# A change to a kernel

A Trainium2 kernel in raw Bass. Each change is traced through the code before it is run; then its result is given, and at the end why.

## The inputs

From the reference program:

~~~python
D_MODEL = 2048
BATCH = 1
SEQ = 256
DEPTH = 1
DEC_BATCH = 8
DEC_SEQ = 1
PAST_LEN = 2048
PAGE_SIZE = 128
A_GROUPS = 8
A_GROUP_DIM = D_MODEL // 16
A_WIDTH = A_GROUPS * A_GROUP_DIM
CHUNK = 128
B_HEADS = 8
B_HEAD_K = 128
B_HEAD_V = D_MODEL // 16
B_KW = B_HEADS * B_HEAD_K
B_VW = B_HEADS * B_HEAD_V
HGRN_CHUNK = 64
N_EXPERTS = 16
N_EXPERT_GROUPS = 4
EXPERTS_PER_GROUP = N_EXPERTS // N_EXPERT_GROUPS
TOP_K = 2
D_FF = D_MODEL // 2
ALPHA = (2.0 * DEPTH) ** 0.25
BETA = (8.0 * DEPTH) ** -0.25
LN_EPS = 1e-5
IN_COLS = 2 * A_WIDTH + 2 * B_KW + 2 * B_VW + 2 * D_MODEL
kernel_name = "hybrid_sgu_hgrn2_grouped_moe_deepnorm_step"
_drawn_inputs = setup_inputs
def setup_inputs(seed: int = 0) -> dict:
    key = jax.random.key(seed)
    ks = jax.random.split(key, 24)
    f32 = jnp.float32
    def nrm(k, shape, scale):
        return scale * jax.random.normal(k, shape, f32)
    return {
        "x_prompt": nrm(ks[0], (BATCH, SEQ, D_MODEL), 1.0),
        "x_sample": nrm(ks[1], (DEC_BATCH, DEC_SEQ, D_MODEL), 1.0),
        "state_hgrn": nrm(ks[2], (DEPTH, DEC_BATCH, B_HEADS, B_HEAD_K, B_HEAD_V), 0.5),
        "w_in": nrm(ks[3], (DEPTH, D_MODEL, IN_COLS), D_MODEL ** -0.5),
        "sgu_ln_g": 1.0 + nrm(ks[4], (DEPTH, A_WIDTH), 0.02),
        "sgu_ln_b": nrm(ks[5], (DEPTH, A_WIDTH), 0.02),
        "w_s": nrm(ks[6], (DEPTH, A_GROUPS, CHUNK, CHUNK), CHUNK ** -0.5),
        "b_s": 1.0 + nrm(ks[7], (DEPTH, A_GROUPS, CHUNK), 0.1),
        "lb_logits": nrm(ks[8], (DEPTH, B_KW), 0.5),
        "hgrn_norm_g": 1.0 + nrm(ks[9], (DEPTH, B_VW), 0.02),
        "w_out_a": nrm(ks[10], (DEPTH, A_WIDTH, D_MODEL), BETA * A_WIDTH ** -0.5),
        "w_out_b": nrm(ks[11], (DEPTH, B_VW, D_MODEL), BETA * B_VW ** -0.5),
        "w_o": nrm(ks[12], (DEPTH, D_MODEL, D_MODEL), BETA * D_MODEL ** -0.5),
        "ln1_g": 1.0 + nrm(ks[13], (DEPTH, D_MODEL), 0.02),
        "ln1_b": nrm(ks[14], (DEPTH, D_MODEL), 0.02),
        "router_w": nrm(ks[15], (D_MODEL, N_EXPERTS), D_MODEL ** -0.5),
        "router_b": nrm(ks[16], (N_EXPERTS,), 0.01),
        "w_gate": nrm(ks[17], (DEPTH, N_EXPERTS, D_MODEL, D_FF), D_MODEL ** -0.5),
        "w_up": nrm(ks[18], (DEPTH, N_EXPERTS, D_MODEL, D_FF), D_MODEL ** -0.5),
        "w_down": nrm(ks[19], (DEPTH, N_EXPERTS, D_FF, D_MODEL), BETA * D_FF ** -0.5),
        "ln2_g": 1.0 + nrm(ks[20], (DEPTH, D_MODEL), 0.02),
        "ln2_b": nrm(ks[21], (DEPTH, D_MODEL), 0.02),
    }
def setup_inputs(seed=0):
    import zlib
    import numpy as np
    out = dict(_drawn_inputs(seed))
    spreads = {}
    factors = {'sgu_ln_g': 22.142,
     'sgu_ln_b': 21.312,
     'hgrn_norm_g': 23.339,
     'ln2_g': 23.55,
     'ln2_b': 22.71,
     'router_b': 2.805,
     'b_s': 4.107}
    for name, (base, spread) in spreads.items():
        noise = np.random.default_rng([zlib.crc32(name.encode()), seed]).standard_normal(out[name].shape)
        drawn = base * np.exp(spread * noise) if base else spread * noise
        out[name] = __import__('jax').numpy.asarray(drawn.astype(out[name].dtype))
    for name, factor in factors.items():
        out[name] = (out[name] * factor).astype(out[name].dtype)
    return out
~~~

## The kernel

This version passes the check below. Parts that the changes do not touch are left out, as marked.

~~~python
from contextlib import ExitStack
import numpy as np
import concourse.bass as bass
from concourse import mybir
F32 = mybir.dt.float32
F32R = mybir.dt.float32r
I32 = mybir.dt.int32
ALU = mybir.AluOpType
ACT = mybir.ActivationFunctionType
AX = mybir.AxisListType
P = 128
D = 2048
NP_ = 256
NS = 8
T = NP_ + NS
KD = D // P
H = 8
W = H * P
FF = D // 2
E = 16
# ... lines 21 to 24 left out
NOVP = NOV // 2
NPAIR = E // 2
# ... lines 27 to 33 left out
N_IN = 80
# ... lines 35 to 38 left out
UNITS = 24
W_FREE = 8
LEVELS = 8
N_SC = 9
# ... lines 43 to 55 left out
def build(nc, x_t, w_in, ws_t, w00, b_s, lng, lnb, lbl, normg, state, woa, wob, wo, ln1g, ln1b, rw, rb,
          wg, wu, wd, ln2g, ln2b, y, st_p, st_s, v_s):
    with ExitStack() as ctx:
        def sem(name):
            return ctx.enter_context(nc.semaphore(name))
# ... lines 61 to 70 left out
        low, low_b = place("ring_low", [P, 4, SLOT])
        low_end, _ = place("low_end", [P, 2 * HT - SLOT])
        high, high_b = place("ring_high", [P, 4, SLOT])
        xt, xt_b = place("xt", [P, KD, T])
        reg_uv, uv_b = place("reg_uv", [P, 3 * HT])
        reg_pk, pk_b = place("reg_pk", [P, 2 * HT])
# ... lines 77 to 82 stand in the diff
        w_lo = parts("w_lo", [P, 4, QW], low_b)
        w_hi01 = parts("w_hi01", [P, 2, QW], low_b + 4 * 4 * QW)
        w_hi2 = parts("w_hi2", [P, QW], high_b + 4 * 13312)
        w_hi = [w_hi01[:, 0, :], w_hi01[:, 1, :], w_hi2[:, :]]
        w_early = [parts(f"w_early{a}", [P, QW], qg_b + 4 * a * HT) for a in range(2)]
        def hi_of(q):
# ... lines 89 to 146 left out
        ln2p = high[:, 0, :].rearrange("p (a c) -> p a c", c=D)
        ln2q = high[:, 1, 0:1024].rearrange("p (a c) -> p a c", c=512)
        acc = reg_qg[:, 0:2 * D].rearrange("p (a c) -> p a c", c=D)
        xtf = xt[:, :, :].rearrange("p k t -> p (k t)")
        hid = xtf[:, 0:512]
        hid_out = hid.rearrange("s (b w f) -> s b w f", b=2, w=2)
        def by_two(bank):
            return bank.rearrange("s (b f w) -> s b w f", b=2, w=2)
        hidt = xtf[:, 512:1024].rearrange("p (j f s) -> p j f s", j=4, f=2)
        ob = xtf[:, 1024:1024 + D]
        acc_s = xtf[:, 1024 + D:1536 + D]
        pick_t = xtf[:, 1536 + D:1536 + D + 2 * P + 32]
        ident, _ = place("ident", [P, P])
        ones, _ = place("ones", [P, P])
        before = reg_qg[:, 2 * D:2 * D + P]
# ... lines 162 to 164 left out
        def take(n):
            a = at[0]
            at[0] += n
            return small[:, a:a + n]
        eps = take(1)
        lbw = take(4 * H).rearrange("p (a h) -> p a h", h=H)
        omlb = take(H)
        ngain = take(H)
        w00b = take(H)
# ... lines 174 to 180 stand in the diff
        ecol = take(E)
        b64 = take(4)
        valid = take(3)
        fqk = take(3 * H * NS).rearrange("p (a h b) -> p a h b", a=3, b=NS)
        wt_at = fqk.rearrange("p a h b -> p (a h b)")[:, 0:3 * NITEM].rearrange("p (a i) -> p a i", i=NITEM)
        sel_at = take(3 * NITEM).rearrange("p (a i) -> p a i", i=NITEM)
        plan = take(1 + NOV).bitcast(I32)
# ... lines 188 to 209 left out
        more, number, which, wtmp = (rtake(4 * E).rearrange("p (e b) -> p e b", b=4) for _ in range(4))
# ... lines 211 to 223 left out
        psum = [ctx.enter_context(nc.psum_tensor(f"bank{b}", [P, 512], F32)) for b in range(8)]
        x_in = [sem(f"x_in{q}") for q in range(4)]; side_in = sem("side_in"); par_in = sem("par_in"); ws_ready = sem("ws_ready"); ln1_in = sem("ln1_in"); router_in = sem("router_in")
        landed = [sem(f"landed{s}") for s in range(8)]
        w_used = sem("w_used")
        first_in = [sem(f"first_in{c}") for c in range(4)]; first_hi = sem("first_hi"); first_lo = sem("first_lo")
        raw_in = [sem(f"raw_in{s}") for s in range(4)]; hi_ready = sem("hi_ready"); lo_ready = sem("lo_ready")
        xh_ready = sem("xh_ready"); xl_ready = sem("xl_ready"); yh_ready = sem("yh_ready"); yl_ready = sem("yl_ready")
        m_sum = sem("m_sum"); mh_ready = sem("mh_ready"); ml_ready = sem("ml_ready"); x_again_in = sem("x_again_in")
        consts = sem("consts"); warm = sem("warm"); pool_chain = sem("pool_chain")
        gemm = sem("gemm"); act_evac = sem("act_evac"); dve_evac = sem("dve_evac")
        lb_exp = sem("lb_exp"); lb_sub = sem("lb_sub")
        f_ready = sem("f_ready"); logf = sem("logf"); k_ready = sem("k_ready")
        i_tr = sem("i_tr"); i_ev = sem("i_ev"); v_tr = sem("v_tr"); v_ev = sem("v_ev")
        lvl_exp = sem("lvl_exp"); lvl_z = sem("lvl_z"); lvl_mm = sem("lvl_mm"); lvl_cp = sem("lvl_cp"); lvl_up = sem("lvl_up")
        kf_tr = sem("kf_tr"); kf_ev = sem("kf_ev"); st_mm = sem("st_mm"); st_ev = sem("st_ev")
        ks_tr = sem("ks_tr"); ks_ev = sem("ks_ev"); s0_in = [sem(f"s0_in{a}") for a in range(4)]
        s_vd = sem("s_vd"); s_mm = sem("s_mm"); s_new = sem("s_new"); s_o = sem("s_o"); s_out = [sem(f"s_out{a}") for a in range(4)]
        o_mm = sem("o_mm"); o_ev = sem("o_ev"); vs_tr = sem("vs_tr"); sgu_mm = sem("sgu_mm"); sgu_ev = sem("sgu_ev")
        v_ln = sem("v_ln"); v_ln_var = sem("v_ln_var"); v_std = sem("v_std")
        o_sq = sem("o_sq"); n_mm = sem("n_mm"); n_std = sem("n_std"); yb_ready = sem("yb_ready")
        upper_free = sem("upper_free"); outs = sem("outs"); vs_out = sem("vs_out")
        h_tr = sem("h_tr"); h_ev = sem("h_ev"); l_var = sem("l_var"); l_std = sem("l_std"); l_inv = sem("l_inv"); l_shift = sem("l_shift"); x1_ready = sem("x1_ready"); res_mm = sem("res_mm"); res_ev = sem("res_ev")
        rw_ready = sem("rw_ready"); sums_mm = sem("sums_mm"); sums_ready = sem("sums_ready"); raw_mm = sem("raw_mm"); raw_ev = sem("raw_ev"); lg_mm = sem("lg_mm"); r_max = sem("r_max"); r_exp = sem("r_exp")
        sel_ready = sem("sel_ready"); rank_mm = sem("rank_mm"); count_mm = sem("count_mm"); plan_ready = sem("plan_ready")
        picked = sem("picked"); g_mm = sem("g_mm"); g_ev = sem("g_ev")
# ... lines 249 to 255 stand in the diff
        LEVEL_AT = [I0 + 4, V0 + 1, V0 + 5, V0 + 10, V0 + 15, V0 + 18, V0 + 21, V0 + 24]
        KFIN_AT, STATE_AT = GA0 + 2, GA0 + 4
        SAMPLE_AT = STATE_AT + 1
        O_AT = SAMPLE_AT + H + 1
        SGU_AT = O_AT + 4
        NORM_AT = SGU_AT + 4
# ... lines 262 to 265 left out
        def _(sp):
            for c in range(4):
                col = TILE_COL[0] * P
                sp.dma_start(first_raw[:, 4 * c:4 * c + 4, :], w_in[4 * P * c:4 * P * (c + 1), col:col + FIRST * P].rearrange("(k p) n -> p k n", p=P)).then_inc(first_in[c], 16)
            for q in range(FIRST, QUANTA):
                if q >= FIRST + 2:
                    sp.wait_ge(gemm, max(FIRST, tiles_done(q - 4)))
                if q < N_IN:
                    col = TILE_COL[q] * P
                    src, kk = w_in[:, col:col + P], KD
                elif q < N_IN + Q_OUT:
                    j = (q - N_IN) // 2
                    src, kk = (woa, wob)[(q - N_IN) % 2][:, 2 * P * j:2 * P * (j + 1)], H
                else:
                    j = q - N_IN - Q_OUT
                    src, kk = wo[:, P * j:P * (j + 1)], KD
                sp.dma_start(raw_of(q).rearrange("p (k n) -> p k n", k=kk),
# ... lines 283 to 289 stand in the diff
                            m = 12 * a + 4 * part + q
# ... lines 291 to 300 stand in the diff
                with sp.Fori(0, pairs) as j:
                    e0 = sp.value_load(plan[0:1, bass.ds(j * 2 + 1, 1)], min_val=0, max_val=E - 1)
                    e1 = sp.value_load(plan[0:1, bass.ds(j * 2 + 2, 1)], min_val=0, max_val=E - 1)
                    expert_pair(j + NPAIR, (e0, e1))
            sp.wait_ge(w_used, pairs * UNITS + ((NPAIR - 1) * UNITS + W_FREE + 19))
            for a, par in enumerate((ln2g, ln2b)):
                sp.dma_start(ln2p[:, a, :], par.partition_broadcast(P)).then_inc(ln2_in, 16)
# ... lines 308 to 322 stand in the diff
            def link(ins):
                n[0] += 1
                ins.then_inc(pool_chain, 1)
                pool.wait_ge(pool_chain, n[0])
            with nc.allow_non_contiguous_dma("small parameters"):
                pool.dma_start(lbw[:, 0, :], lbl).then_inc(par_in, 16)
                pool.dma_start(ngain, normg).then_inc(par_in, 16)
                pool.dma_start(w00b, w00.partition_broadcast(P)).then_inc(par_in, 16)
            link(pool.memset(ident[:, :], 0.0))
            link(pool.affine_select(out=ident[:, :], in_=ident[:, :], compare_op=ALU.not_equal, fill=1.0, base=0,
                                    pattern=[[-1, P]], channel_multiplier=1))
            pool.memset(eps, EPS)
# ... lines 335 to 364 left out
            for h in range(H):
# ... lines 366 to 376 left out
                if h == 4:
                    pool.wait_ge(v_ln, 3)
                    pool.dma_start(v_s, vtm[0:NS, 2, :]).then_inc(vs_out, 16)
# ... lines 380 to 403 left out
            pool.nop().then_inc(quarter_ready, 1)
# ... lines 405 to 409 left out
        def _(pe):
# ... lines 411 to 586 left out
            for r in range(Q_OUT):
# ... lines 588 to 591 left out
                for f in range(2):
                    cols = slice(P * f, P * f + P)
# ... lines 594 to 613 left out
            for j in range(KD):
# ... lines 615 to 620 left out
                if j == 0:
                    pe.wait_ge(gemm, N_IN + N_OUT)
                    pe.sem_inc(w_used, 5)
# ... lines 624 to 661 left out
            def unit(i, m):
                pe.wait_ge(landed[slot_of(m)], i * 48 + 16 * (m // 8 + 1))
                return ring_slot(slot_of(m))
            def gate_or_up(i, a, part, q):
                wt = unit(i, 12 * a + 4 * part + q).rearrange("p (k n) -> p k n", k=4)
# ... lines 667 to 671 left out
                mm.then_inc(w_used, 1)
            def residual(c):
# ... lines 674 to 677 left out
                for a in range(2):
                    rows = slice(32 * a, 32 * a + KD)
                    for j in range(4):
                        row = 32 * a + 4 * c + j
# ... lines 682 to 696 left out
            def pick_transposed(i, first=False):
                pe.wait_ge(weighted, i + 1)
                if not first:
                    pe.wait_ge(sc_ev, i * N_SC)
                for tt in range(3):
                    m = P if tt < 2 else 32
                    mm = pe.transpose(psum[7][:, P * tt:P * tt + m], pick[0:m, tt, :, :].rearrange("p a s -> p (a s)"), ident[0:m, 0:m])
                mm.then_inc(pick_tr, 1)
            def down(i, a, gathered_next=True):
                pe.wait_ge(hid_ready, i * 2 + (a + 1))
                if a == 0 and not gathered_next:
                    pe.wait_ge(res_ev, 4)
                if a and gathered_next:
                    pe.wait_ge(g_ev, i * 4 + 10)
                for j in range(4):
                    mm = pe.transpose(psum[6][:, P * j:P * (j + 1)], hid[:, P * j:P * (j + 1)], ident[:, :])
                mm.then_inc(hid_tr, 1)
                pe.wait_ge(hid_ev, i * 2 + (a + 1))
                pe.wait_ge(ob_act, i * 2 + (a + 1))
                pe.wait_ge(ob_dve, i * 2 + (a + 1))
                for q in range(4):
                    wt = unit(i, 12 * a + 8 + q).rearrange("p (k n) -> p k n", k=2)
                    for kk in range(2):
                        k = 2 * q + kk
                        for nn in range(4):
# ... lines 722 to 727 stand in the diff
                pe.wait_ge(pick_ev, i + 1)
                for nn in range(4):
                    mm = pe.matmul(psum[6][32 * nn:32 * nn + 32, :], pick_t[:, 2 * P:2 * P + 32], ob[:, 512 * nn:512 * nn + 512], start=True, stop=True)
                mm.then_inc(sc_mm, 1)
                for b in range(1, N_SC):
                    tt, nn = divmod(b - 1, 4)
                    if b > 1:
                        pe.wait_ge(sc_ev, i * N_SC + (b - 1))
                    pe.matmul(psum[6 + b % 2][:, :], pick_t[:, P * tt:P * tt + P], ob[:, 512 * nn:512 * nn + 512], start=True, stop=True).then_inc(sc_mm, 1)
            def pair(i, first=False, last=False):
                expert(i, 0, not first, last)
# ... lines 739 to 748 stand in the diff
                pair(i)
            pair(NPAIR - 1, last=True)
            pe.wait_ge(plan_ready, 1)
            pairs = pe.value_load(plan[0:1, 0:1], min_val=0, max_val=NOVP)
            with pe.If(pairs > 0):
                gather(NPAIR)
                with pe.Fori(0, pairs) as j:
                    pair(j + NPAIR)
            pe.wait_ge(quarter_ready, 1)
            for n in range(2):
                pe.wait_ge(s_part, n + 1)
                pe.matmul(psum[n][:, 0:1], quarter, mv[:, 2, n:n + 1], start=True, stop=True).then_inc(s_avg, 1)
        @block.scalar
        def _(act):
# ... lines 763 to 768 left out
            def hi_part(q):
                if q < QUANTA:
# ... lines 771 to 774 left out
                    act.copy(hi_of(q), raw_of(q)).then_inc(hi_ready, 1)
            for c in range(4):
                act.dma_start(raw_x[:, 4 * c:4 * c + 4, :], x_t[4 * P * c:4 * P * (c + 1), :].rearrange("(k p) t -> p k t", p=P)).then_inc(x_in[c], 16)
            for c in range(4):
                act.wait_ge(x_in[c], 16)
                act.copy(x_hi[:, 4 * c:4 * c + 4, :], raw_x[:, 4 * c:4 * c + 4, :]).then_inc(xh_ready, 1)
                act.wait_ge(first_in[c], 16)
                for q in range(FIRST):
                    act.copy(chunk(hi_of(q), c), chunk_of(first_raw, q, c)).then_inc(first_hi, 1)
# ... lines 784 to 798 left out
            for n in range(N_IN):
                name, j = evac_of[n]
                act.wait_ge(gemm, n + 1)
                src = psum[n % 4][:, 0:T]
                if name == "f":
                    act.activation(pcum[:, j, :], src, ACT.Sigmoid)
                    act.activation(kf[:, j, :], src, ACT.Sigmoid, scale=-1.0).then_inc(act_evac, 1)
                else:
# ... lines 807 to 818 left out
                    act.activation(dest[name][:, j, :], src, func[name]).then_inc(act_evac, 1)
# ... lines 820 to 836 left out
                if n == LEVEL_AT[3] + 1:
                    for tt in range(3):
                        m = P if tt < 2 else NS
                        act.wait_ge(v_ln_var, tt + 1)
                        act.activation(mv[0:m, tt, 2:3], mv[0:m, tt, 1:2], ACT.Sqrt, bias=eps[0:m, :]).then_inc(v_std, 1)
# ... lines 842 to 844 left out
                if n == NORM_AT:
                    for h in range(H):
                        act.wait_ge(n_mm, h + 1)
                        act.activation(ostd[:, h, :], psum[4 + h % 4][:, 0:T], ACT.Sqrt, bias=eps, scale=1.0 / P).then_inc(n_std, 1)
                if n == Y_AT:
                    act.wait_ge(upper_free, 1)
                    for br, src in ((0, u), (1, qf)):
                        act.copy(y_parts[:, br, 0, :, :], src).then_inc(yh_ready, 1)
            for r in range(Q_OUT):
                if r + 3 < Q_OUT + 2:
                    hi_part(N_IN + r + 3)
                if r % 2 == 1:
                    act.wait_ge(m_sum, r // 2 + 1)
                    act.copy(m_hi[:, r - 1:r + 1, :], gb[:, r - 1:r + 1, :]).then_inc(mh_ready, 1)
            for j in range(KD):
                hi_part(N_IN + Q_OUT + j + 2)
            act.activation(spare[:, 0:1], eps, ACT.Sqrt)
            act.wait_ge(raw_mm, 1)
            act.copy(lg_fm, psum[7][0:E, 0:T]).then_inc(raw_ev, 1)
            act.wait_ge(l_var, 1)
            act.activation(mv[:, :, 2], mv[:, :, 1], ACT.Sqrt, bias=eps).then_inc(l_std, 1)
            act.activation(spare[:, 1:2], eps, ACT.Exp)
# ... lines 867 to 869 left out
            for r in range(4):
                for tt in range(3):
                    m = P if tt < 2 else NS
                    out = x1[0:m, tt, 512 * r:512 * r + 512]
                    bias, scale = nm[0:m, tt:tt + 1], mv[0:m, tt, 3:4]
                    if r < 3:
                        act.activation(out, out, ACT.Identity, bias=bias, scale=scale).then_inc(x1_ready, 1)
# ... lines 877 to 906 stand in the diff
            def link(ins):
                chain[0] += 1
                ins.then_inc(dve_chain, 1)
                dve.wait_ge(dve_chain, chain[0])
            def lo_to(q_end):
                while lo_next[0] <= min(q_end, QUANTA - 1):
                    q = lo_next[0]
                    dve.wait_ge(hi_ready, q + 1 - FIRST)
                    dve.tensor_tensor(lo_of(q), raw_of(q), hi_of(q).bitcast(F32), ALU.subtract).then_inc(lo_ready, 1)
# ... lines 916 to 919 left out
            for c in range(4):
                part = slice(4 * c, 4 * c + 4)
                dve.wait_ge(xh_ready, c + 1)
                dve.tensor_tensor(x_lo[:, part, :], raw_x[:, part, :], x_hi[:, part, :].bitcast(F32), ALU.subtract).then_inc(xl_ready, 1)
                for q in range(FIRST):
                    dve.wait_ge(first_hi, FIRST * c + q + 1)
                    dve.tensor_tensor(chunk_of(lo_first, q, c), chunk_of(first_raw, q, c), chunk(hi_of(q), c).bitcast(F32), ALU.subtract).then_inc(first_lo, 1)
# ... lines 927 to 929 left out
            dve.tensor_tensor(lbw[:, 1, :], lbw[:, 0, :], lbw[:, 0, :], ALU.subtract).then_inc(lb_sub, 1)
# ... lines 931 to 935 left out
            for h in range(H):
# ... lines 937 to 939 left out
                ins = dve.tensor_scalar(kf[:, h, :], kf[:, h, :], omlb[:, h:h + 1], None, ALU.mult)
# ... lines 941 to 963 left out
            def decay(lv, n):
# ... lines 965 to 970 left out
                dve.tensor_tensor(halves(pcum, h, 1), halves(pcum, h, 1), total(pcum, h, 0), ALU.add).then_inc(lvl_up, 1)
# ... lines 972 to 991 left out
            for tt in range(3):
                m = P if tt < 2 else NS
                row = vtm[0:m, tt, :]
                for j in range(2):
                    ins = dve.bn_stats(stat[0:m, tt, j, :], row[:, 512 * j:512 * j + 512])
                link(ins)
                dve.bn_aggr(mv[0:m, tt, 0:2], stat[0:m, tt, 0:2, :].rearrange("p n s -> p (n s)")).then_inc(v_ln_var, 1)
                dve.wait_ge(v_ln_var, tt + 1)
            level_done(3, LEVEL_AT[3])
            for tt in range(3):
                lo_to(U0 - 2 + tt)
                m = P if tt < 2 else NS
                row = vtm[0:m, tt, :]
# ... lines 1005 to 1022 left out
            for r in range(2):
                ins = dve.tensor_copy(scum[:, 4 * r:4 * r + 4, 0:P], psum[4 + r][:, :].rearrange("p (h v) -> p h v", v=P))
            ins.then_inc(st_ev, 1)
            dve.wait_ge(ks_tr, 1)
            for r in range(2):
                ins = dve.tensor_copy(ks_rows[0:NS, 512 * r:512 * r + 512], psum[6 + r][0:NS, :])
            ins.then_inc(ks_ev, 1)
            for h in range(H):
# ... lines 1031 to 1039 left out
                for r in range(2):
                    ins = dve.tensor_tensor(s0b[a][:, 4 * r:4 * r + 4, :], s0b[a][:, 4 * r:4 * r + 4, :],
# ... lines 1042 to 1064 left out
            for h in range(H):
                ins = dve.scalar_tensor_tensor(out=qf[:, h, :], in0=qf[:, h, :], scalar=ngain[:, h:h + 1], in1=gf[:, h, :],
                                               op0=ALU.mult, op1=ALU.mult)
            for r in range(4):
# ... lines 1069 to 1071 left out
                ins = dve.reciprocal(ostd[:, two, :], ostd[:, two, :])
# ... lines 1073 to 1092 left out
            for r in range(Q_OUT):
                if r == SUMS_AT:
                    dve.wait_ge(router_in, 16 * 4)
                    for a, out in enumerate((rwg, rwb)):
                        ins = dve.tensor_tensor(out, rw_fm, ln1_fm[:, a, :].unsqueeze(2).broadcast_to([P, KD, E]), ALU.mult)
                    ins.then_inc(rw_ready, 1)
                if r == SUMS_AT + 2:
                    dve.wait_ge(sums_mm, 1)
                    for a, out in enumerate((wsum, bsum)):
                        ins = dve.tensor_reduce(out.unsqueeze(2), psum[7][:, KD * E * a:KD * E * (a + 1)].rearrange("p (k e) -> p e k", e=E), AX.X, ALU.add)
                    link(ins)
                    dve.tensor_tensor(bsum, bsum, rbw, ALU.add).then_inc(sums_ready, 1)
                for f in range(2):
# ... lines 1106 to 1108 left out
                    if r % 2 == 0:
                        ins = dve.tensor_tensor(ga[:, j, :], ga[:, j, :], psum[n % 4][:, 0:T], ALU.mult)
# ... lines 1111 to 1126 left out
            def last_stats(half):
                for tt in range(3):
                    m = P if tt < 2 else NS
                    dve.wait_ge(h_tr, 9 + 3 * half + tt + 1)
                    ins = dve.bn_stats(stat[0:m, tt, 3 + half, :], psum[4 + tt][0:m, 256 * half:256 * half + 256])
                return ins
            for j in range(KD):
# ... lines 1134 to 1141 left out
                dve.scalar_tensor_tensor(out=xt[:, j, :], in0=xt[:, j, :], scalar=ALPHA, in1=psum[n % 4][:, 0:T],
                                         op0=ALU.mult, op1=ALU.add).then_inc(dve_evac, 1)
# ... lines 1144 to 1150 left out
            for tt in range(3):
                m = P if tt < 2 else NS
                ins = dve.bn_aggr(mv[0:m, tt, 0:2], stat[0:m, tt, :, :].rearrange("p n s -> p (n s)"))
            ins.then_inc(l_var, 1)
            dve.wait_ge(l_std, 1)
            dve.reciprocal(mv[:, :, 3], mv[:, :, 2]).then_inc(l_inv, 1)
# ... lines 1157 to 1160 left out
            for tt in range(3):
                ins = dve.scalar_tensor_tensor(out=logit[:, tt, :], in0=wsum, scalar=nm[:, tt:tt + 1], in1=bsum, op0=ALU.mult, op1=ALU.add)
            link(ins)
            dve.wait_ge(lg_mm, 1)
            for tt in range(3):
                m = P if tt < 2 else NS
                ins = dve.scalar_tensor_tensor(out=logit[0:m, tt, :], in0=psum[0][0:m, E * tt:E * (tt + 1)], scalar=mv[0:m, tt, 3:4],
# ... lines 1168 to 1170 left out
            dve.tensor_tensor(logit, logit, r1[:, :, 0:1].broadcast_to([P, 3, E]), ALU.subtract).then_inc(r_max, 1)
# ... lines 1172 to 1199 left out
            def take_gathered(p):
                for r in range(4):
                    dve.wait_ge(g_mm, p * 4 + (r + 1))
                    for k in range(4 * r, 4 * r + 4):
                        ins = dve.tensor_scalar(xg[:, k, :], psum[7 - r % 2][:, P * (k % 4):P * (k % 4) + P], gain_fm[:, 0, k:k + 1], gain_fm[:, 1, k:k + 1],
                                                ALU.mult, ALU.add)
                    ins.then_inc(g_ev, 1)
            dve.sem_inc(ob_dve, 1)
# ... lines 1208 to 1222 left out
            def further_block(j):
                link(dve.tensor_scalar(which, number, float(j), None, ALU.is_equal))
                link(dve.tensor_tensor(which, which, more, ALU.mult))
                link(dve.tensor_reduce(of_block, which, AX.X, ALU.add))
                for tt in range(3):
                    link(dve.tensor_tensor(wtmp, sel_at[:, tt, 0:E].unsqueeze(2).broadcast_to([P, E, 4]), b64.unsqueeze(1).broadcast_to([P, E, 4]), ALU.subtract))
                    link(dve.tensor_tensor(wtmp, wtmp, which, ALU.mult))
                    link(dve.tensor_reduce(r1[:, tt, 0:1], wtmp, AX.XY, ALU.add))
                dve.tensor_copy(sel_at[:, :, E + j:E + j + 1], r1[:, :, 0:1])
                link(dve.tensor_tensor(comb, wt_at[:, :, 0:E], of_block.unsqueeze(1).broadcast_to([P, 3, E]), ALU.mult))
                dve.tensor_reduce(wt_at[:, :, E + j:E + j + 1], comb, AX.X, ALU.add)
                link(dve.tensor_tensor(of_block, of_block, ecol, ALU.mult))
                link(dve.tensor_reduce(planf[:, 1 + j:2 + j], of_block, AX.X, ALU.add))
            def plan_end():
                link(dve.tensor_reduce(planf[:, 0:1], nmore, AX.X, ALU.add))
                link(dve.tensor_scalar(evens, ecol[:, 0:NOVP], 2.0, None, ALU.mult))
                link(dve.tensor_tensor(evens, planf[:, 0:1].broadcast_to([P, NOVP]), evens, ALU.is_gt))
                link(dve.tensor_reduce(planf[:, 0:1], evens, AX.X, ALU.add))
                dve.tensor_copy(plan, planf).then_inc(plan_ready, 1)
# ... lines 1242 to 1249 stand in the diff
                dve.tensor_copy(ob[64 * a:64 * a + 64, 1024:1536], psum[5][0:64, :])
                dve.tensor_copy(ob[64 * a:64 * a + 64, 1536:2048], psum[5][64:128, :]).then_inc(ob_dve, 1)
            def add_scattered(i):
                dve.wait_ge(sc_mm, i * N_SC + 1)
                dve.tensor_tensor(acc_s, acc_s, psum[6][:, :], ALU.add).then_inc(sc_ev, 1)
                for b in range(1, N_SC):
                    tt, nn = divmod(b - 1, 4)
                    part = acc[:, tt, 512 * nn:512 * nn + 512]
                    dve.wait_ge(sc_mm, i * N_SC + (b + 1))
                    dve.tensor_tensor(part, part, psum[6 + b % 2][:, :], ALU.add).then_inc(sc_ev, 1)
# ... lines 1260 to 1262 left out
            def residual(c):
                gain, bias = psum[2 + 2 * (c % 2)], psum[3 + 2 * (c % 2)]
                quad = slice(32 * c, 32 * c + 32)
                first = slice(0, 32)
                dve.wait_ge(res_mm, c + 1)
                for tt in range(2):
                    part = acc[:, tt, 512 * c:512 * c + 512]
                    dve.scalar_tensor_tensor(out=part1[:, tt, :], in0=natural(tt, slice(0, P), c), scalar=ALPHA, in1=gain[:, :], op0=ALU.mult, op1=ALU.mult)
                    dve.scalar_tensor_tensor(out=part, in0=bias[:, :], scalar=ALPHA, in1=part, op0=ALU.mult, op1=ALU.add)
                dve.scalar_tensor_tensor(out=part1[quad, 2, :], in0=natural(2, first, c), scalar=ALPHA, in1=gain[first, :], op0=ALU.mult, op1=ALU.mult)
                dve.scalar_tensor_tensor(out=acc_s[quad, :], in0=bias[quad, :], scalar=ALPHA, in1=acc_s[quad, :], op0=ALU.mult, op1=ALU.add).then_inc(res_ev, 1)
                dve.wait_ge(res_ev, c + 1)
                for tt in range(2):
                    part = acc[:, tt, 512 * c:512 * c + 512]
                    dve.tensor_tensor(part, part, part1[:, tt, :], ALU.add)
                link(dve.tensor_tensor(acc_s[quad, :], acc_s[quad, :], part1[quad, 2, :], ALU.add))
            def pair(i, last=False):
                weigh(i)
                if last:
                    for c in range(4):
                        residual(c)
                hidden(i, 0)
# ... lines 1285 to 1295 stand in the diff
            choose_next(0)
            for j in range(1, 5):
                further_block(j)
            result(0, 0)
            for j in range(5, NOV):
                further_block(j)
            plan_end()
            hidden(0, 1)
            take_gathered(1)
            result(0, 1)
            add_scattered(0)
            with dve.Fori(1, NPAIR - 1) as i:
                pair(i)
            pair(NPAIR - 1, last=True)
            dve.wait_ge(plan_ready, 1)
            pairs = dve.value_load(plan[0:1, 0:1], min_val=0, max_val=NOVP)
            with dve.If(pairs > 0):
                choose(NPAIR)
# ... lines 1314 to 1358 stand in the diff
    from concourse.bass_utils import run_bass_kernel_spmd as run
    a = {k: np.asarray(v) for k, v in inputs.items()}
    f32 = {
        "x_t": np.concatenate([a["x_prompt"][0], a["x_sample"][:, 0]]).T,
        "w_in": a["w_in"][0],
# ... lines 1364 to 1387 left out
~~~

## The check

Each version is built for the chip and then run in the instruction-level simulator with its race detector on. The run must end, and the outputs must be finite and agree with the reference within bounds. A version can fail by a data race, a semaphore race, a deadlock, NaN or inf, wrong values, a read of memory that it has not written, or a refusal by the build. The simulator fills memory that was never written with NaN and refuses most reads of bytes that still belong to an earlier tile.

## Change 1, to the kernel above

~~~diff
--- before.py
+++ after.py
@@ -77,6 +77,8 @@
         reg_qg, qg_b = place("reg_qg", [P, 2 * HT])
         def ring_slot(s):
             return low[:, s, :] if s < 4 else high[:, s - 4, :]
+        def by_block(slot):
+            return slot.rearrange("p (k n) -> p k n", k=8)
         def slot_of(m):
             return (m + 3) % 8
         raw_w = low[:, 0:2, :].rearrange("p s (h w) -> p (s h) w", w=QW)
@@ -174,7 +176,7 @@
         stat = take(90).rearrange("p (a n s) -> p a n s", a=3, s=6)
         mv = take(3 * 4).rearrange("p (a s) -> p a s", s=4)
         nm = take(3)
-        spare = take(2)
+        spare = take(3)
         iota_far = take(CAP)
         iota_i = take(CAP).bitcast(I32)
         order = take(EG * EG).rearrange("p (e f) -> p e f", f=EG)
@@ -249,7 +251,7 @@
         silu = sem("silu"); hid_ready = sem("hid_ready"); hid_tr = sem("hid_tr"); hid_ev = sem("hid_ev")
         ob_act = sem("ob_act"); ob_dve = sem("ob_dve"); weighted = sem("weighted"); pick_tr = sem("pick_tr"); pick_ev = sem("pick_ev")
         sc_mm = sem("sc_mm"); sc_ev = sem("sc_ev")
-        ln2_in = sem("ln2_in"); ln2q_in = sem("ln2q_in"); quarter_ready = sem("quarter_ready"); s_part = sem("s_part"); s_avg = sem("s_avg"); y_shift = sem("y_shift"); y_norm = sem("y_norm"); y_ready = sem("y_ready"); ys_ready = sem("ys_ready"); y_out = sem("y_out")
+        ln2_in = sem("ln2_in"); ln2q_in = sem("ln2q_in"); quarter_ready = sem("quarter_ready"); s_part = sem("s_part"); s_avg = sem("s_avg"); y_shift = sem("y_shift"); lob_act = sem("lob_act"); lob_dve = sem("lob_dve"); acc_new = sem("acc_new"); y_mul = sem("y_mul"); again = sem("again"); y_ready = sem("y_ready"); ys_ready = sem("ys_ready"); y_out = sem("y_out")
         zeroed = sem("zeroed"); dve_chain = sem("dve_chain")
         I0, V0, U0, GA0, GB0 = (start_of(s) for s in ("i", "v", "u", "ga", "gb"))
         DIAG_AT, I_TR_AT, V_TR_AT = I0 + 1, (I0 + 5, V0), (V0 + 4, V0 + 8)
@@ -283,7 +285,7 @@
                              src.rearrange("(k p) n -> p k n", p=P)).then_inc(raw_in[q % 4], 16)
                 if q == N_IN + 8:
                     sp.dma_start(xt[:, :, :], x_t.rearrange("(k p) t -> p k t", p=P)).then_inc(x_again_in, 16)
-            def expert_pair(i, experts):
+            def expert_pair(i, experts, last=False):
                 for a in range(2):
                     for part, wt in enumerate((wg, wu, wd)):
                         for q in range(4):
@@ -291,10 +293,15 @@
                             s = slot_of(m)
                             sp.wait_ge(w_used, i * UNITS + (W_FREE + m - 7))
                             rows = (FF if part == 2 else D) // 4
-                            src = wt[experts[a], q * rows:(q + 1) * rows, :].rearrange("(p k) n -> p (k n)", p=P)
-                            sp.dma_start(ring_slot(s), src).then_inc(landed[s], 16)
-            with sp.Fori(0, NPAIR) as i:
+                            if last and m >= UNITS - 4:
+                                src = wt[experts[a], :, 512 * q:512 * q + 512].rearrange("(k p) n -> p k n", p=P)
+                                sp.dma_start(by_block(ring_slot(s)), src).then_inc(landed[s], 16)
+                            else:
+                                src = wt[experts[a], q * rows:(q + 1) * rows, :].rearrange("(p k) n -> p (k n)", p=P)
+                                sp.dma_start(ring_slot(s), src).then_inc(landed[s], 16)
+            with sp.Fori(0, NPAIR - 1) as i:
                 expert_pair(i, (i * 2, i * 2 + 1))
+            expert_pair(NPAIR - 1, (E - 2, E - 1), last=True)
             sp.wait_ge(plan_ready, 1)
             pairs = sp.value_load(plan[0:1, 0:1], min_val=0, max_val=NOVP)
             with sp.If(pairs > 0):
@@ -308,15 +315,15 @@
             for a, par in enumerate((ln2g, ln2b)):
                 for nn in range(4):
                     sp.dma_start(ln2q[32 * nn:32 * nn + 32, a, :], par[512 * nn:512 * nn + 512].partition_broadcast(32)).then_inc(ln2q_in, 16)
-            sp.wait_ge(y_ready, 1)
-            sp.dma_start(y[0:P, :], acc[:, 0, :]).then_inc(y_out, 16)
-            sp.wait_ge(ys_ready, 1)
-            for nn in range(4):
-                sp.dma_start(y[2 * P:2 * P + NS, 512 * nn:512 * nn + 512], acc_s[32 * nn:32 * nn + NS, :]).then_inc(y_out, 16)
-            for n, cols in ((2, slice(0, D // 2)), (3, slice(D // 2, D))):
-                sp.wait_ge(y_ready, n)
-                sp.dma_start(y[P:2 * P, cols], acc[:, 1, cols]).then_inc(y_out, 16)
-            sp.wait_ge(y_out, 16 * 7)
+            for tt in range(2):
+                for c in range(4):
+                    sp.wait_ge(y_ready, 4 * tt + c + 1)
+                    sp.dma_start(y[P * tt:P * tt + P, 512 * c:512 * c + 512], acc[:, tt, 512 * c:512 * c + 512]).then_inc(y_out, 16)
+                if tt == 0:
+                    sp.wait_ge(ys_ready, 1)
+                    for nn in range(4):
+                        sp.dma_start(y[2 * P:2 * P + NS, 512 * nn:512 * nn + 512], acc_s[32 * nn:32 * nn + NS, :]).then_inc(y_out, 16)
+            sp.wait_ge(y_out, 16 * 12)
         @block.gpsimd
         def _(pool):
             n = [0]
@@ -722,6 +729,42 @@
                             mm = pe.matmul(psum[4 + nn // 2][64 * (nn % 2):64 * (nn % 2) + 64, :], hidt[:, k % 4, k // 4, :],
                                            wt[:, kk, 512 * nn:512 * nn + 512], start=(k == 0), stop=(k == 7))
                     mm.then_inc(w_used, 1)
+            def down_last(i):
+                pe.wait_ge(hid_ready, i * 2 + 2)
+                for j in range(4):
+                    mm = pe.transpose(psum[6][:, P * j:P * (j + 1)], hid[:, P * j:P * (j + 1)], ident[:, :])
+                mm.then_inc(hid_tr, 1)
+                pe.wait_ge(hid_ev, i * 2 + 2)
+                pe.wait_ge(ob_act, i * 2 + 2)
+                pe.wait_ge(ob_dve, i * 2 + 2)
+                pe.wait_ge(pick_ev, i + 1)
+                for c in range(4):
+                    if c >= 2:
+                        pe.wait_ge(lob_act, c - 1)
+                        pe.wait_ge(lob_dve, c - 1)
+                    wt = by_block(unit(i, 20 + c))
+                    for k in range(8):
+                        for half in range(2):
+                            mm = pe.matmul(psum[4 + c % 2][64 * half:64 * half + 64, 0:256], hidt[:, k % 4, k // 4, :],
+                                           wt[:, k, 256 * half:256 * half + 256], start=(k == 0), stop=(k == 7))
+                    mm.then_inc(w_used, 1)
+                    if c:
+                        scatter_last(i, c - 1)
+                scatter_last(i, 3)
+                for nn in range(4):
+                    mm = pe.matmul(psum[4][32 * nn:32 * nn + 32, :], pick_t[:, 2 * P:2 * P + 32], ob[:, 512 * nn:512 * nn + 512], start=True, stop=True)
+                mm.then_inc(sc_mm, 1)
+            def scatter_last(i, c):
+                if c < 3:
+                    pe.wait_ge(lob_act, c + 1)
+                    pe.wait_ge(lob_dve, c + 1)
+                else:
+                    pe.wait_ge(ob_act, i * 2 + 3)
+                    pe.wait_ge(ob_dve, i * 2 + 3)
+                for tt in range(2):
+                    if c:
+                        pe.wait_ge(sc_ev, i * N_SC + 2 * (c - 1) + tt + 1)
+                    pe.matmul(psum[6 + tt][:, :], pick_t[:, P * tt:P * tt + P], ob[:, 512 * c:512 * c + 512], start=True, stop=True).then_inc(sc_mm, 1)
             def scatter(i):
                 pe.wait_ge(ob_act, i * 2 + 3)
                 pe.wait_ge(ob_dve, i * 2 + 3)
@@ -739,10 +782,12 @@
                 pick_transposed(i, first)
                 down(i, 0, not last)
                 expert(i, 1)
-                if not last:
+                if last:
+                    down_last(i)
+                else:
                     gather(i + 1)
-                down(i, 1, not last)
-                scatter(i)
+                    down(i, 1)
+                    scatter(i)
             pe.wait_ge(picked, 1)
             pair(0, first=True)
             with pe.Fori(1, NPAIR - 1) as i:
@@ -877,30 +922,39 @@
                     else:
                         act.activation(in_four(out), by_four(psum[4 + tt][0:m, :]), ACT.Identity, bias=bias, scale=scale).then_inc(x1_ready, 1)
             act.sem_inc(ob_act, 1)
-            def pair(i):
+            def pair(i, last=False):
                 for a in range(2):
                     act.wait_ge(w_used, i * UNITS + (W_FREE + 12 * a + 8))
-                    act.activation(hid_out, by_two(psum[2 * a][:, :]), ACT.Silu).then_inc(silu, 1)
+                    if last and a:
+                        act.activation(hid, psum[2][:, :], ACT.Silu).then_inc(silu, 1)
+                    else:
+                        act.activation(hid_out, by_two(psum[2 * a][:, :]), ACT.Silu).then_inc(silu, 1)
                     if a == 0:
                         act.wait_ge(pick_tr, i + 1)
                         act.copy(pick_t, psum[7][:, 0:2 * P + 32]).then_inc(pick_ev, 1)
                     act.wait_ge(hid_tr, i * 2 + (a + 1))
                     act.copy(hidt.rearrange("p j f s -> p (j f s)"), psum[6][:, :]).then_inc(hid_ev, 1)
-                    act.wait_ge(w_used, i * UNITS + (W_FREE + 12 * a + 12))
-                    act.copy(ob[64 * a:64 * a + 64, 0:512], psum[4][0:64, :])
-                    act.copy(ob[64 * a:64 * a + 64, 512:1024], psum[4][64:128, :]).then_inc(ob_act, 1)
-            with act.Fori(0, NPAIR) as i:
+                    if last and a:
+                        act.activation(spare[:, 2:3], eps, ACT.Sqrt)
+                        for c in range(4):
+                            act.wait_ge(w_used, i * UNITS + (W_FREE + 20 + c + 1))
+                            act.copy(ob[64:128, 512 * c:512 * c + 256], psum[4 + c % 2][0:64, 0:256]).then_inc(lob_act if c < 3 else ob_act, 1)
+                    else:
+                        act.wait_ge(w_used, i * UNITS + (W_FREE + 12 * a + 12))
+                        act.copy(ob[64 * a:64 * a + 64, 0:512], psum[4][0:64, :])
+                        act.copy(ob[64 * a:64 * a + 64, 512:1024], psum[4][64:128, :]).then_inc(ob_act, 1)
+            with act.Fori(0, NPAIR - 1) as i:
                 pair(i)
+            pair(NPAIR - 1, last=True)
             act.wait_ge(plan_ready, 1)
             pairs = act.value_load(plan[0:1, 0:1], min_val=0, max_val=NOVP)
             with act.If(pairs > 0):
                 with act.Fori(0, pairs) as j:
                     pair(j + NPAIR)
-            for n, (m, row) in enumerate(((mv[:, 0, :], acc[:, 0, :]), (mv[:, 2, :], acc_s), (mv[:, 1, :], acc[:, 1, :]))):
-                act.wait_ge(l_var, n + 2)
-                act.activation(m[:, 2:3], m[:, 1:2], ACT.Sqrt, bias=eps).then_inc(l_std, 1)
-                act.wait_ge(y_shift, n + 1)
-                act.activation(row, row, ACT.Identity, bias=m[:, 0:1], scale=m[:, 3:4]).then_inc(y_norm, 1)
+            act.wait_ge(l_var, 3)
+            act.activation(mv[:, 0:2, 2], mv[:, 0:2, 1], ACT.Sqrt, bias=eps).then_inc(l_std, 1)
+            act.wait_ge(l_var, 4)
+            act.activation(mv[:, 2, 2:3], mv[:, 2, 1:2], ACT.Sqrt, bias=eps).then_inc(l_std, 1)
         @block.vector
         def _(dve):
             chain = [0]
@@ -1242,8 +1296,23 @@
             def weigh(p):
                 dve.tensor_tensor(pick[:, :, :, :], pick[:, :, :, :], wt_at[:, :, bass.ds(p * 2, 2)].unsqueeze(3).broadcast_to([P, 3, 2, CAP]),
                                   ALU.mult).then_inc(weighted, 1)
-            def hidden(i, a):
+            def out_part(i, c):
+                dve.wait_ge(w_used, i * UNITS + (W_FREE + 20 + c + 1))
+                dve.tensor_copy(ob[64:128, 512 * c + 256:512 * c + 512], psum[4 + c % 2][64:128, 0:256]).then_inc(lob_dve if c < 3 else ob_dve, 1)
+            def add_part(i, c):
+                for tt in range(2):
+                    part = acc[:, tt, 512 * c:512 * c + 512]
+                    dve.wait_ge(sc_mm, i * N_SC + (2 * c + tt + 1))
+                    dve.tensor_tensor(part, part, psum[6 + tt][:, :], ALU.add).then_inc(sc_ev, 1)
+                for tt in range(2):
+                    dve.wait_ge(sc_ev, i * N_SC + (2 * c + tt + 1))
+                    ins = dve.bn_stats(stat[:, tt, c, :], acc[:, tt, 512 * c:512 * c + 512])
+                return ins
+            def hidden(i, a, last=False):
                 dve.wait_ge(silu, i * 2 + (a + 1))
+                if last:
+                    dve.tensor_tensor(hid, hid, psum[3][:, :], ALU.mult).then_inc(hid_ready, 1)
+                    return
                 dve.tensor_tensor(hid_out, hid_out, by_two(psum[2 * a + 1][:, :]), ALU.mult).then_inc(hid_ready, 1)
             def result(i, a):
                 dve.wait_ge(w_used, i * UNITS + (W_FREE + 12 * a + 12))
@@ -1285,11 +1354,19 @@
                 if not last:
                     choose_next(i)
                 result(i, 0)
-                hidden(i, 1)
-                if not last:
+                hidden(i, 1, last)
+                if last:
+                    out_part(i, 0)
+                    for c in range(3):
+                        out_part(i, c + 1)
+                        add_part(i, c)
+                    link(add_part(i, 3))
+                    dve.wait_ge(sc_mm, i * N_SC + N_SC)
+                    dve.tensor_tensor(acc_s, acc_s, psum[4][:, :], ALU.add).then_inc(sc_ev, 1)
+                else:
                     take_gathered(i + 1)
-                result(i, 1)
-                add_scattered(i)
+                    result(i, 1)
+                    add_scattered(i)
             weigh(0)
             further_block(0)
             hidden(0, 0)
@@ -1314,45 +1391,58 @@
                 take_gathered(NPAIR)
                 with dve.Fori(0, pairs) as j:
                     pair(j + NPAIR)
-            def tile_stats(tt):
-                for j in range(4):
-                    ins = dve.bn_stats(stat[:, tt, j, :], acc[:, tt, 512 * j:512 * j + 512])
-                link(ins)
+                for tt in range(2):
+                    for c in range(4):
+                        dve.wait_ge(sc_ev, pairs * N_SC + NPAIR * N_SC)
+                        ins = dve.bn_stats(stat[:, tt, c, :], acc[:, tt, 512 * c:512 * c + 512])
+                ins.then_inc(again, 1)
+                dve.wait_ge(again, 1)
+            ms = mv[:, 2, :]
+            for tt in range(2):
                 dve.bn_aggr(mv[:, tt, 0:2], stat[:, tt, 0:4, :].rearrange("p n s -> p (n s)")).then_inc(l_var, 1)
-            def scale_and_shift(n, m):
-                dve.wait_ge(l_std, n + 2)
-                link(dve.reciprocal(m[:, 3:4], m[:, 2:3]))
-                dve.scalar_tensor_tensor(out=m[:, 0:1], in0=m[:, 0:1], scalar=-1.0, in1=m[:, 3:4],
-                                         op0=ALU.mult, op1=ALU.mult).then_inc(y_shift, 1)
-            ms = mv[:, 2, :]
             dve.wait_ge(sc_ev, pairs * N_SC + NPAIR * N_SC)
             link(dve.bn_stats(stat[:, 2, 0, :], acc_s))
             dve.bn_aggr(ms[:, 0:2], stat[:, 2, 0, :]).then_inc(s_part, 1)
-            tile_stats(0)
+            dve.wait_ge(l_std, 2)
+            link(dve.reciprocal(mv[:, 0:2, 3], mv[:, 0:2, 2]))
+            dve.wait_ge(ln2_in, 32)
+            def centred(n):
+                tt, c = divmod(n, 4)
+                cols = slice(512 * c, 512 * c + 512)
+                dve.scalar_tensor_tensor(out=acc[:, tt, cols], in0=acc[:, tt, cols], scalar=mv[:, tt, 0:1], in1=ln2p[:, 0, cols],
+                                         op0=ALU.subtract, op1=ALU.mult).then_inc(y_mul, 1)
+            def scaled(n):
+                tt, c = divmod(n, 4)
+                cols = slice(512 * c, 512 * c + 512)
+                dve.wait_ge(y_mul, n + 1)
+                dve.scalar_tensor_tensor(out=acc[:, tt, cols], in0=acc[:, tt, cols], scalar=mv[:, tt, 3:4], in1=ln2p[:, 1, cols],
+                                         op0=ALU.mult, op1=ALU.add).then_inc(y_ready, 1)
+            centred(0)
             dve.wait_ge(s_part, 1)
             dve.wait_ge(s_avg, 1)
+            centred(1)
             link(dve.tensor_tensor(ms[:, 2:3], ms[:, 0:1], psum[0][:, 0:1], ALU.subtract))
+            scaled(0)
             link(dve.tensor_tensor(ms[:, 2:3], ms[:, 2:3], ms[:, 2:3], ALU.mult))
+            centred(2)
             dve.tensor_tensor(ms[:, 1:2], ms[:, 1:2], ms[:, 2:3], ALU.add).then_inc(s_part, 1)
-            scale_and_shift(0, mv[:, 0, :])
+            scaled(1)
+            centred(3)
+            scaled(2)
             dve.wait_ge(s_avg, 2)
             dve.tensor_copy(ms[:, 0:1], psum[0][:, 0:1])
             dve.tensor_copy(ms[:, 1:2], psum[1][:, 0:1]).then_inc(l_var, 1)
-            tile_stats(1)
-            scale_and_shift(1, ms)
-            dve.wait_ge(ln2_in, 32)
-            dve.wait_ge(y_norm, 1)
-            link(dve.tensor_tensor(acc[:, 0, :], acc[:, 0, :], ln2p[:, 0, :], ALU.mult))
-            scale_and_shift(2, mv[:, 1, :])
-            dve.tensor_tensor(acc[:, 0, :], acc[:, 0, :], ln2p[:, 1, :], ALU.add).then_inc(y_ready, 1)
+            scaled(3)
+            centred(4)
+            dve.wait_ge(l_std, 3)
+            link(dve.reciprocal(ms[:, 3:4], ms[:, 2:3]))
             dve.wait_ge(ln2q_in, 16 * 8)
-            dve.wait_ge(y_norm, 2)
-            link(dve.tensor_tensor(acc_s, acc_s, ln2q[:, 0, :], ALU.mult))
-            dve.tensor_tensor(acc_s, acc_s, ln2q[:, 1, :], ALU.add).then_inc(ys_ready, 1)
-            dve.wait_ge(y_norm, 3)
-            for cols in (slice(0, D // 2), slice(D // 2, D)):
-                link(dve.tensor_tensor(acc[:, 1, cols], acc[:, 1, cols], ln2p[:, 0, cols], ALU.mult))
-                dve.tensor_tensor(acc[:, 1, cols], acc[:, 1, cols], ln2p[:, 1, cols], ALU.add).then_inc(y_ready, 1)
+            link(dve.scalar_tensor_tensor(out=acc_s, in0=acc_s, scalar=ms[:, 0:1], in1=ln2q[:, 0, :], op0=ALU.subtract, op1=ALU.mult))
+            dve.scalar_tensor_tensor(out=acc_s, in0=acc_s, scalar=ms[:, 3:4], in1=ln2q[:, 1, :], op0=ALU.mult, op1=ALU.add).then_inc(ys_ready, 1)
+            for n in range(5, 8):
+                centred(n)
+                scaled(n - 1)
+            scaled(7)
 def kernel(**inputs):
     import numpy as np
     import concourse.bacc as bacc
~~~

### Trace

1. Hunks in order.
- `by_block` views a ring slot as 8 blocks. `spare` grows from 2 to 3 columns.
- Semaphores `lob_act`, `lob_dve`, `acc_new`, `y_mul` and `again` are added; `y_norm` goes.
- SP peels the last pair and loads its units 20 to 23 by column block.
- SP's output becomes 8 chunk stores plus 4 sample stores.
- PE gains `down_last` and `scatter_last` on banks 4 to 7.
- ACT peels the last pair, writes `hid` unpermuted, evacuates quarter banks and drops the final Identity passes.
- DVE gains `out_part` and `add_part`, with statistics taken during the adds, and a new final norm on `acc`, `acc_s` and `mv`.

2. Does the new weight layout meet the new `hid` order? The old load put row 256q+2p+kk in block 2q+kk, and `by_two` permuted `hid` to suit. The new load, `"(k p) n -> p k n"`, puts row 128k+p in block k.
- With `hid` unpermuted, half b of bank 2 holds hidden columns 512b to 512b+511. Transpose j takes 128j to 128j+127, so hidden index 128k+p lies in `hidt[:, k % 4, k // 4, :]`.
- For k=5 that is j=1 in half 1, index 640+p, and the weight row is 128·5+p.
- Both `Silu` into `hid` and `hidden(..., last)` drop the permutation together. The orders agree.

3. Slots and loads. The units m=20..23 satisfy `m >= UNITS - 4`. `slot_of` gives 7, 0, 1, 2, each used for the third time in the pair, and `unit` waits for i·48+48. One block load is 8·512=4096 elements per partition, as 2·2048 was. SP's wait for m=23 is W_FREE+16, met by gate and up units before any down unit. Each of four c groups adds one to `w_used`, so the 24 per pair stays whole for later pairs.

4. Does ln2 overwrite live weights? `ln2p` is slot 4 and `ln2q` lies in slot 5, last used by m=17 and m=18. The wait for W_FREE+19 covers both, and slots 7, 0, 1, 2 are elsewhere. Closed.

5. PE, DVE and ACT by hand, with i=7.
- `down_last` waits `hid_ready` 16, `ob_act` 16, `ob_dve` 16. The initial `sem_inc` of 1 plus 14 for earlier pairs plus one for a=0 makes 16, so banks 4 and 5 are drained.
- c=0 fills bank 4 columns 0:256 and c=1 fills bank 5. Then `scatter_last(0)` needs `lob` 1.
- DVE does `out_part(0)`, `out_part(1)`, `add_part(0)`; both copies need only groups 0 and 1.
- c=2 needs `lob` 1, then rewrites bank 4. `scatter_last(1)` needs `lob` 2 and `sc_ev` 63+1 and 63+2, which `add_part(0)` gives.
- DVE's `out_part(2)` waits for group 2, which precedes scatter 1 on PE. c=3 needs `lob` 2; scatter 2 needs `lob` 3 and `add_part(1)`.
- The last scatter needs `ob_act` and `ob_dve` 17, given by c=3 on each engine. No cycle appears.

6. Do the scatter counts close? `sc_mm` gets 8 chunk increments and one for the samples, and `sc_ev` gets 8 plus one. Both make `N_SC`=9. `add_part` waits 2c+tt+1, matching the PE issue order. The semaphores are raised by one engine each.

7. PSUM overlaps. ACT reads partitions 0:64 and DVE 64:128 of the same bank, possibly at once. The Trainium skill's PSUM page counts a collision per bank and 32-partition quadrant and measures different quadrants of one bank as clean; these are quadrants 0,1 against 2,3.
- PE meanwhile writes the other bank. The two halves of a group start in separate quadrants, and that page limits what a first matmul clears to the written quadrants of the bank, so neither half harms the other.
- The sample matmul takes bank 4 after group 2 was drained (`lob` 3, waited in scatter 2).
- Banks 6 and 7 before scatter 0 are freed by `hid_ev` and `pick_ev`.

8. Does `ob` get the right cells? Bank half 0 holds columns 512c to 512c+255, which ACT copies to `ob[64:128, ...]`; half 1 goes to the next 256 by DVE. Rows 0:64 came from a=0. Scatter reads all 128 partitions of the chunk with both signals held.

9. Statistics. Each `bn_stats` waits for the `sc_ev` of its own add, so the Vector page's warning on same-engine read-after-write is met. `link(add_part(i, 3))` covers the last one before `bn_aggr`. Residual terms entered `acc` before `hidden(i, 0)`. With further pairs, statistics are redone under the full `sc_ev` wait, and `again` replaces `link` inside the `If`, so `chain` is not upset when the branch is skipped.

10. Further pairs reuse bank 4. `pick_transposed` waits `sc_ev` i·9=72 at i=8, which includes the sample add from bank 4. The body of `gather` is left out; its freedom of banks 6 and 7 cannot be read here.

11. The final norm. `l_var`: 1 from the first norm, then 2 and 3 from the two aggregates; ACT's wait for 3 gives `l_std` 2. The copy pair gives `l_var` 4, and `l_std` 3 follows. DVE asks for 2 and 3.
- ACT touches elements 1, 2, 5, 6 of `mv` while DVE writes 8 and 9: disjoint. ACT's write of element 10 comes after `s_avg` 2, hence after DVE's last use of it.
- `s_part` 1 and 2 meet the two quarter matmuls; `ms[:, 0:1]` is overwritten only after both.

12. Values and order. `centred` gives (acc−mean)·g and `scaled` multiplies by the reciprocal and adds the bias, the same norm. `scaled(n)` waits `y_mul` n+1, and centred calls run 0..7 in order. `y_ready` rises 1..8 in chunk order, as SP reads. The sample form is linked between its two steps. SP waits 16·12 for 8+4 stores.

13. Leftovers. `spare[:, 2:3]` is written only, from `eps`. The extra column shifts `small` by 4 bytes; the size of `small` is in a line left out. No printed line reads `y_norm`. The Sqrt preload is followed only by copies before the real Sqrt, or by Silu when further pairs run, which forces a new load.

14. Weighing. No fault is found in the printed lines. The riskiest new access is the simultaneous ACT and DVE read of one bank in `out_part` and its ACT twin, closed by the disjoint partitions `[0:64, 0:256]` and `[64:128, 0:256]`. The size of `small` and the hidden `gather` are the remaining doubts. The forecast is a pass.

Verdict before the run: it passes the check (chance of passing: 80 in 100).

### Result

The version passed the check. It also gave the right result on a Trainium2 chip.

## Why change 1 passed

A near version failed with a data race:

~~~text
RaceCondition: Single-core race (core 0)
READ(small_69) without proper synchronization with prior op WRITE(small_69) which is DVE instruction #921, but this READ is only synchronized with DVE instructions through #920.
Prior Instruction I-11093 : DVE BNStatsAggregate out=[dt.float32@small_69_set+151:[[616, 128], [1, 2]]] in=[dt.float32@small_69_set+87:[[616, 128], [1, 24]]]  update:S[l_var]++1
Current Instruction I-9450 : ACT Activation wait:S[l_var]>=2 out=[dt.float32@small_69_set+149:[[616, 128], [4, 2]]] in=[dt.float32@small_69_set+148:[[616, 128], [4, 2]], dt.float32@small_69_set:[[616, 128], [1, 1]], 1, 0] func=ActivationFunctionType.Sqrt  update:S[l_std]++1
~~~

From that version to this one:

~~~diff
--- before.py
+++ after.py
@@ -252,5 +252,5 @@
         ob_act = sem("ob_act"); ob_dve = sem("ob_dve"); weighted = sem("weighted"); pick_tr = sem("pick_tr"); pick_ev = sem("pick_ev")
         sc_mm = sem("sc_mm"); sc_ev = sem("sc_ev")
-        ln2_in = sem("ln2_in"); ln2q_in = sem("ln2q_in"); quarter_ready = sem("quarter_ready"); s_part = sem("s_part"); s_avg = sem("s_avg"); y_shift = sem("y_shift"); lob_act = sem("lob_act"); lob_dve = sem("lob_dve"); acc_new = sem("acc_new"); y_mul = sem("y_mul"); y_ready = sem("y_ready"); ys_ready = sem("ys_ready"); y_out = sem("y_out")
+        ln2_in = sem("ln2_in"); ln2q_in = sem("ln2q_in"); quarter_ready = sem("quarter_ready"); s_part = sem("s_part"); s_avg = sem("s_avg"); y_shift = sem("y_shift"); lob_act = sem("lob_act"); lob_dve = sem("lob_dve"); acc_new = sem("acc_new"); y_mul = sem("y_mul"); again = sem("again"); y_ready = sem("y_ready"); ys_ready = sem("ys_ready"); y_out = sem("y_out")
         zeroed = sem("zeroed"); dve_chain = sem("dve_chain")
         I0, V0, U0, GA0, GB0 = (start_of(s) for s in ("i", "v", "u", "ga", "gb"))
@@ -952,7 +952,7 @@
                 with act.Fori(0, pairs) as j:
                     pair(j + NPAIR)
-            act.wait_ge(l_var, 2)
+            act.wait_ge(l_var, 3)
             act.activation(mv[:, 0:2, 2], mv[:, 0:2, 1], ACT.Sqrt, bias=eps).then_inc(l_std, 1)
-            act.wait_ge(l_var, 3)
+            act.wait_ge(l_var, 4)
             act.activation(mv[:, 2, 2:3], mv[:, 2, 1:2], ACT.Sqrt, bias=eps).then_inc(l_std, 1)
         @block.vector
@@ -1396,5 +1396,6 @@
                         dve.wait_ge(sc_ev, pairs * N_SC + NPAIR * N_SC)
                         ins = dve.bn_stats(stat[:, tt, c, :], acc[:, tt, 512 * c:512 * c + 512])
-                link(ins)
+                ins.then_inc(again, 1)
+                dve.wait_ge(again, 1)
             ms = mv[:, 2, :]
             for tt in range(2):
~~~

The easiest place to break was ACT's first final Sqrt. It reads `mv[:, 0:2, 1]`, both tiles' variances, in one instruction. `l_var` already stands at 1 from the first norm. The two `bn_aggr` calls bring it to 2 and 3, and only 3 says that tile 1's variance is written. The line that holds is `act.wait_ge(l_var, 3)`, with `act.wait_ge(l_var, 4)` for the sample row.

The near version waited for 2 and 3, one too low, and the message names that pair. The aggregate writes columns 151 and 152 of `small`; the Sqrt, with `wait:S[l_var]>=2`, reads 148 and 152. Column 152 is tile 1's variance. The count of 2 orders ACT only after tile 0's aggregate, DVE #920, not after #921. The rule, that a read on another engine must be ordered after the write, here by the semaphore value it waits for, comes from the message and the code's counts.

The near version also had `link(ins)` inside the `If`, now `again`. `link` raises its count when the code is built, so a skipped branch would leave later `dve_chain` waits short: likely a hang, and not what the message reports.

The trace in hindsight. The forecast was right. Step 11 decided it: it counted `l_var` as 1, then 2 and 3, then 4, and matched ACT's waits of 3 and 4. Step 9 saw why `again` stands in place of `link`.

Step 3 is false where it says the W_FREE+16 wait is "met by gate and up units before any down unit". Those 16 units are m=0 to 15: gate and up 0 to 7, down 8 to 11, gate 12 to 15. Four down units are among them.

Steps 2 and 10 rested on left-out lines: the body of `gate_or_up` for the column order in bank 2, and `gather` for banks 6 and 7. Step 13 left the size of `small` open. The pass settles the size and the column order; the banks only for the paths that ran.

To carry over. When one instruction starts to consume the results of several increments of a semaphore, recount the total from the kernel's start, earlier phases included, and check that the wait reaches the last producer. When sync is put in a runtime `If`, check that its count also holds when the branch is skipped.
